# A change to a kernel

A Trainium2 kernel in raw Bass. Each change is traced through the code before it is run; then its result is given, and at the end why.

## The inputs

From the reference program:

~~~python
D_MODEL = 1024
BATCH = 1
SEQ = 256
DEPTH = 4
DEC_BATCH = 8
DEC_SEQ = 1
PAST_LEN = 1024
PAGE_SIZE = 128
N_MIXERS = 3
N_A = (DEPTH + 2) // 3
N_B = (DEPTH + 1) // 3
N_C = DEPTH // 3
EPS = 1e-6
F32 = jnp.float32
M_DINNER = 2 * D_MODEL
M_HEADDIM = 64
M_HEADS = M_DINNER // M_HEADDIM
M_GROUPS = 4
M_DSTATE = 128
M_CONV = 4
M_GN = M_GROUPS * M_DSTATE
M_CONV_DIM = M_DINNER + 2 * M_GN
M_PROJ = M_DINNER + M_CONV_DIM + M_HEADS
M_CHUNK = 128
N_HEADS = 16
HEAD_DIM = D_MODEL // N_HEADS
KV_HEADS = 4
HPG = N_HEADS // KV_HEADS
KV_DIM = KV_HEADS * HEAD_DIM
CMP_BLOCK = 32
CMP_STRIDE = 16
SEL_BLOCK = 64
SEL_TOPK = 16
WINDOW = 512
SEL_QBLK = 32
WIN_QBLK = 128
NSA_PROJ = N_HEADS * HEAD_DIM + 6 * KV_DIM + 3 * N_HEADS
SCALE = HEAD_DIM ** -0.5
REL_BUCKETS = 32
REL_MAX_DIST = 128
H_DK = 128
H_HEADS = D_MODEL // H_DK
H_DV = D_MODEL // H_HEADS
H_CHUNK = 32
MOE_GROUPS = 4
MOE_EPG = 4
MOE_EXPERTS = MOE_GROUPS * MOE_EPG
MOE_TOPK = 2
MOE_FF = 512
~~~

The reference program's inputs, by name, type and shape:

~~~text
x_prompt: float32 [1, 256, 1024]
x_sample: float32 [8, 1, 1024]
state_ssm: float32 [2, 8, 32, 64, 128]
state_conv: float32 [2, 8, 3, 3072]
cache_kv_cmp: float32 [1, 80, 128, 2, 4, 64]
cache_kv_sel: float32 [1, 80, 128, 2, 4, 64]
cache_kv_win: float32 [1, 8, 512, 2, 4, 64]
state_hgrn: float32 [1, 8, 8, 128, 128]
page_table: int32 [8, 8]
norm_g: float32 [4, 2, 1024]
rel_table: float32 [32, 16]
m_w_in: float32 [2, 1024, 5152]
m_conv_w: float32 [2, 4, 3072]
m_conv_b: float32 [2, 3072]
m_dt_bias: float32 [2, 32]
m_a_log: float32 [2, 32]
m_d: float32 [2, 32]
m_norm_g: float32 [2, 2048]
m_w_out: float32 [2, 2048, 1024]
n_w_in: float32 [1, 1024, 2608]
n_q_g: float32 [1, 64]
n_k_g: float32 [1, 3, 64]
n_cmp_pe: float32 [1, 2, 32, 64]
n_cmp_w1: float32 [1, 2, 2048, 64]
n_cmp_w2: float32 [1, 2, 64, 64]
n_w_out: float32 [1, 1024, 1024]
h_w_in: float32 [1, 1024, 4096]
h_lb: float32 [4, 1024]
h_norm_g: float32 [1, 128]
h_w_out: float32 [1, 1024, 1024]
moe_w_rg: float32 [4, 1024, 4]
moe_b_rg: float32 [4, 4]
moe_w_re: float32 [4, 1024, 16]
moe_b_re: float32 [4, 16]
moe_w1: float32 [4, 16, 1024, 512]
moe_w3: float32 [4, 16, 1024, 512]
moe_w2: float32 [4, 16, 512, 1024]
~~~

## The kernel

This version passes the check below. Parts that the changes do not touch are left out, as marked.

~~~python
import math
from contextlib import ExitStack, contextmanager
import numpy as np
import concourse.bass as bass
from concourse import mybir
ALU = mybir.AluOpType
ACT = mybir.ActivationFunctionType
AX = mybir.AxisListType
F32 = mybir.dt.float32
I32 = mybir.dt.int32
U32 = mybir.dt.uint32
D = 1024
LP = 256
NB = 8
T = LP + NB
KT = D // 128
# ... lines 17 to 20 left out
NCH = 24
# ... lines 22 to 32 left out
HC = 32
NHC = LP // HC
HBS = 4
# ... lines 36 to 41 stand in the diff
LATE = 10
QUEUE = SLOTS + LATE
PARTS_OF_PAIR = 12
FILLS = PARTS_OF_PAIR * NE // 2 // QUEUE
SLOT = 2048
EK = D // 128
# ... lines 48 to 53 left out
def constants():
# ... lines 55 to 80 left out
    c["slot_no"] = np.tile(np.arange(2 * CAP) - UNTAKEN * 1.0, (128, 1))
# ... lines 82 to 88 left out
    off, at = {}, 0
# ... lines 90 to 110 left out
class Count:
# ... lines 112 to 114 left out
    def one(self):
        self.n += self.step
        return self.sem, self.step
    def of(self, i, per, k):
        return self.sem, i * (per * self.step) + (self.start + k * self.step)
    def now(self):
        return self.sem, self.turn + self.n
    def at(self, k):
        return self.sem, self.start + k * self.step
# ... lines 124 to 131 left out
class Core:
    def __init__(self, nc, ctx):
        self.nc, self.ctx, self.counts, self.blocks = nc, ctx, {}, 0
        self.owned, self.spare, self.made = {}, {}, 0
        self.bank = [ctx.enter_context(nc.psum_tensor(f"bank{i}", [128, 512], F32)) for i in range(8)]
    def sb(self, name, shape, dt=F32, ctx=None):
        return (ctx or self.ctx).enter_context(self.nc.sbuf_tensor(name, shape, dt))
    def count(self, name, step=1):
        if name not in self.counts:
            self.counts[name] = Count(self.ctx.enter_context(self.nc.semaphore(name)), step)
        return self.counts[name]
    @contextmanager
    def own(self):
        def count(name, step=1, soft=False):
            if name not in self.owned:
                spare = self.spare.setdefault((step, soft), [])
                if spare:
                    c = spare.pop()
                else:
                    c = Count(self.ctx.enter_context(self.nc.semaphore(f"own_{self.made}")), step)
                    self.made += 1
                c.start, c.soft = c.n, soft
                self.owned[name] = c
            return self.owned[name]
# ... lines 156 to 171 left out
        self.core = core
# ... lines 173 to 207 left out
def build(nc, I, O):
    with ExitStack() as ctx:
        core = Core(nc, ctx)
        sb, count, bank = core.sb, core.count, core.bank
# ... lines 212 to 214 left out
        xT = sb("xT", [128, KT, T])
# ... lines 216 to 221 left out
        def cst(name):
            a, n = coff[name]
            return consts[:, a:a + n]
# ... lines 225 to 227 left out
        ident, ones = cst("ident"), cst("ones")
# ... lines 229 to 267 left out
            def link(ins):
                ins.then_inc(*c.one())
                eng.wait_ge(*c.now())
                return ins
# ... lines 272 to 378 left out
def ssd_layer(env, count, j, layer):
    (nc, core, I, O, W, cst, par, xT, uT, eps, scratch, linker, ident, ones, w_dt) = (
        env[k] for k in ("nc", "core", "I", "O", "W", "cst", "par", "xT", "uT", "eps", "scratch", "linker", "ident", "ones", "w_dt"))
    bank = core.bank
# ... lines 383 to 390 left out
    conv_begun, dec_added, conv_silu = count("conv_begun"), count("dec_added"), count("conv_silu")
# ... lines 392 to 411 left out
    x_squared, x_sums, x_root, u_done = count("x_squared"), count("x_sums"), count("x_root"), count("u_done")
# ... lines 413 to 424 left out
    with ExitStack() as st:
        def sb(name, shape, dt=F32):
            return core.sb(n + name, shape, dt, st)
# ... lines 428 to 460 left out
        with core.block() as block:
# ... lines 462 to 728 left out
            def _(act):
# ... lines 730 to 748 left out
                def scale(i):
# ... lines 750 to 866 left out
            def _(dve):
                env["scale_u"](layer)
                link = linker(dve, dt_dve)
                def conv(p):
# ... lines 871 to 873 left out
                    for k in (2, 1, 0):
                        s = 3 - k
                        ins = nc.vector.scalar_tensor_tensor(out=o[:, s:LP], in0=ps[:, 0:LP - s], scalar=par("conv_w", (j * NCH + c) * 4 + k),
# ... lines 877 to 880 left out
                    ins.then_inc(*tile_taken.one())
                def conv_dec(g):
                    a = CI + 4 * g if g < 2 else 4 * (g - 2)
                    dve.wait_ge(*tile_taken.at(4 * g + 4))
                    nc.vector.tensor_tensor(xbc[:, a:a + 4, LP:T], xbc[:, a:a + 4, LP:T], pre[:, a:a + 4], ALU.add).then_inc(*dec_added.one())
# ... lines 886 to 902 left out
                def sum_y(i):
                    dve.wait_ge(*h_read.at(i + 1))
                    nc.vector.tensor_reduce(ys[:, i], tmp[:, i % 2], AX.X, ALU.add).then_inc(*tmp_read.one())
                def weigh(u):
# ... lines 907 to 911 left out
                    for out, r in ((xdt, 0), (xdd, 32)):
                        ins = nc.vector.tensor_tensor(out[:, u % 2].rearrange("p (h d) -> p h d", h=8), src,
                                                      nat[:, u % 2, r + 8 * g:r + 8 * g + 8].rearrange("p (h o) -> p h o", o=1).to_broadcast([128, 8, 64]),
                                                      ALU.mult)
                    ins.then_inc(*x_weighed.one())
# ... lines 917 to 1015 left out
                for t in range(KT):
# ... lines 1017 to 1019 left out
                    nc.vector.tensor_tensor(xT[:, t], xT[:, t], part[t % 2], ALU.add).then_inc(*out_added.one())
# ... lines 1021 to 1023 left out
def moe(env, layer):
    (nc, core, I, O, W, cst, par, xT, uT, eps, scratch, linker, ident, ones) = (
        env[k] for k in ("nc", "core", "I", "O", "W", "cst", "par", "xT", "uT", "eps", "scratch", "linker", "ident", "ones"))
    count, bank = core.count, core.bank
    pe_done, act_done, dve_done = (count(n) for n in ("pe_done", "act_done", "dve_done"))
    n = f"e{layer}_"
    TT = 3
    tok0 = (T - 128, 0, 128)
    PAIR = 2 * CAP
    PAIRS = NE // 2
    FOUR = 4
    with ExitStack() as st:
        def sb(name, shape, dt=F32):
            return core.sb(n + name, shape, dt, st)
# ... lines 1038 to 1044 left out
        comb = sb("comb", [128, TT, 16])
        taken = sb("taken", [128, TT + 1, NE])
        row = sb("row", [128, TT * NE])
        most = sb("most", [128, 1])
        crowded = sb("crowded", [1, 1], mybir.dt.int32)
        u_nat = sb("u_nat", [128, TT, EK, 128])
# ... lines 1051 to 1057 stand in the diff
        halves = tuple((t, h) for t in range(TT) for h in range(2))
        mark = {}
        first = W.used
# ... lines 1061 to 1073 left out
        def in_room(at, shape):
            size = math.prod(shape[1:])
            names = "abcd"[:len(shape) - 1]
            flat = room[0:shape[0], at:at + size]
            return flat.rearrange(f"p ({' '.join(names)}) -> p {' '.join(names)}", **dict(zip(names, shape[1:])))
# ... lines 1079 to 1083 left out
        pos, base = sb("pos", [128, 2, NE]), sb("base", [128, TT, NE])
        held = sb("held", [128, 2, NE])
        spot, jump, bound = (sb(name, [128, 2, PAIRS]) for name in ("spot", "jump", "bound"))
        slot, weight = sb("slot", [128, TT, PAIRS]), sb("weight", [128, TT, PAIRS])
        from_prompt, from_last = sb("from_prompt", [128, 2, CAP]), sb("from_last", [128, 2, CAP], I32)
        xg = in_room(648, [128, EK, PAIR])
        sg = in_room(1672, [PAIR, FF])
# ... lines 1091 to 1105 stand in the diff
            _, full, _, parts, fills = place(number(p, key))
            return full.sem, 16 * parts * (fills + 1)
        def full_in(g, p, key):
# ... lines 1109 to 1116 left out
        gate_filled, up_filled, turned, down_filled = count("gate_filled"), count("up_filled"), count("turned"), count("down_filled")
        gathered, back_filled, weights_turned = count("gathered"), count("back_filled"), count("weights_turned")
        gate_ready, hT_ready, yg_ready, from_row_ready = count("gate_ready"), count("hT_ready"), count("yg_ready"), count("from_row_ready")
# ... lines 1120 to 1125 stand in the diff
        norms = [{name: count(f"{name}_{way}") for name in ("x_squared", "x_norm_step")} for way in ("gathered", "dense")]
        dense_total = {h_filled: 4 * NE, y_filled: 8 * NE, comb_turned: 1, silu_done: 4 * NE, h_used: 4 * NE + 2, weighted: 4 * NE + 2,
# ... lines 1128 to 1136 stand in the diff
            for c, total in (("x_squared", KT), ("x_norm_step", 4)):
                gathered_total[norms[0][c]] = dense_total[norms[1][c]] = total
        if layer == 3:
            for way, totals in zip(y_sent, (gathered_total, dense_total)):
                totals[way] = 16 * KT
        def store_y(act, sent, ended):
            for c in range(KT):
                act.wait_ge(*ended(c))
                act.dma_start(O["yT"][:, c], xT[:, c]).then_inc(*sent.one())
        def square_x(act, norm, b, ended):
            for c in range(KT):
# ... lines 1148 to 1150 left out
                nc.scalar.activation(x_sq[:, c], xT[:, c], ACT.Square).then_inc(*norm["x_squared"].one())
            act.wait_ge(*norm["x_norm_step"].at(1))
            nc.scalar.activation(x_rs[:], bank[b][:, 0:env["QT4"]], ACT.Sqrt, bias=eps[:, 0:1], scale=1.0 / D).then_inc(*norm["x_norm_step"].one())
        def sum_x(pe, norm, b):
            for c in range(KT):
                pe.wait_ge(*norm["x_squared"].at(c + 1))
                mm = env["sum_quarters"](b, c, x_sq[:, c])
            mm.then_inc(*norm["x_norm_step"].one())
            env["keep_warm"](ones, xT[:, 0], 2)
            pe.wait_ge(*norm["x_norm_step"].at(3))
            env["spread_quarters"](x_rs[:]).then_inc(*norm["x_norm_step"].one())
        def norm_x(dve, norm):
            dve.wait_ge(*norm["x_norm_step"].at(2))
            nc.vector.reciprocal(x_rs[:], x_rs[:]).then_inc(*norm["x_norm_step"].one())
        def only(norm, *names):
            return tuple(norm[name] for name in names) if layer < 3 else ()
        def stored(way):
            return (y_sent[way],) if layer == 3 else ()
        def leave(eng, totals, counts):
            for c in counts:
                eng.sem_inc(c.sem, totals[c])
        with core.block() as block:
# ... lines 1173 to 1183 left out
            def _(dve):
                link = linker(dve, dve_done)
                TTn = nc.vector.tensor_tensor
# ... lines 1187 to 1211 left out
                link(nc.vector.scalar_tensor_tensor(out=row[:], in0=taken[:, 0:TT].rearrange("p t e -> p (t e)"), scalar=-float(UNTAKEN),
                                                    in1=bank[0][:, 0:TT * NE], op0=ALU.mult, op1=ALU.add))
                first, second = slice(0, PAIRS), slice(PAIRS, NE)
                rows = row[:].rearrange("p (t e) -> p t e", t=TT)
                def rows_to_first(ready):
                    place_of = row[:].rearrange("p (t e q) -> p t e q", t=TT, e=2)[:, :, :, 0:1]
# ... lines 1218 to 1231 stand in the diff
                    link(nc.vector.tensor_scalar(base[:, 2], bank[0][:, TT * NE:(TT + 1) * NE], -float(UNTAKEN), None, ALU.add))
                    link(nc.vector.tensor_scalar(pos[:].rearrange("p t e -> p (t e)"), bank[0][:, NE:TT * NE], -float(UNTAKEN), None, ALU.add))
                def free_places(done):
                    link = linker(dve, done)
                    link(TTn(pos[:], pos[:], base[:, 0:2], ALU.subtract))
                    link(TTn(held[:], base[:, 1:3], base[:, 0:2], ALU.subtract))
                    link(TTn(spot[:], pos[:, :, first], pos[:, :, second], ALU.add))
# ... lines 1239 to 1241 left out
                    link(TTn(bound[:], base[:, 0:2, second], held[:, :, first], ALU.subtract))
                    link(nc.vector.scalar_tensor_tensor(out=bound[:], in0=spot[:], scalar=-float(CAP), in1=bound[:], op0=ALU.add, op1=ALU.is_ge))
                    link(TTn(bound[:], bound[:], held[:, :, second], ALU.mult))
                    link(TTn(spot[:], spot[:], jump[:], ALU.add))
                    link(TTn(spot[:], spot[:], bound[:], ALU.add))
                    link(TTn(jump[:], taken[:, 1:TT, first], taken[:, 1:TT, second], ALU.add))
                    link(nc.vector.scalar_tensor_tensor(out=spot[:], in0=jump[:], scalar=2.0 * UNTAKEN, in1=spot[:], op0=ALU.mult, op1=ALU.add))
# ... lines 1249 to 1260 stand in the diff
                                            places.to_broadcast([128, NE, NB]), ALU.is_equal).then_inc(*first_rows.one())
                def add_decode(h, p):
                    few = xg[:, 4 * h:4 * h + 4].rearrange("p k (e r) -> p k e r", e=2)[:, :, :, 0:NB]
                    decode = x_dec[:, 4 * h:4 * h + 4].rearrange("p k (e q) r -> p k e (q r)", e=2)[:, :, :, bass.ds(p * NB, NB)]
                    nc.vector.tensor_tensor(few, few, decode, ALU.add).then_inc(*xg_ready.one())
                def fill_first(h):
                    nc.vector.tensor_copy(xg[:, 4 * h:4 * h + 4], bank[X[h]][:].rearrange("p (k r) -> p k r", k=4)).then_inc(*xg_copied.one())
                    dve.wait_ge(*xg_copied.now())
                    add_decode(h, 0)
                def fill(p):
                    def spread(mask):
                        return mask[:].rearrange("p (o e) r -> p o (e r)", o=1).to_broadcast([128, 4, PAIR])
                    dve.wait_ge(*to_row_ready.now())
                    for h in range(2):
                        dve.wait_ge(*gathered.of(p, 2, 3 + h))
                        nc.vector.tensor_tensor(xg[:, 4 * h:4 * h + 4], bank[Y[h]][:].rearrange("p (k r) -> p k r", k=4), spread(from_prompt), ALU.mult) \
                            .then_inc(*xg_copied.one())
                    for h in range(2):
                        dve.wait_ge(*xg_copied.now())
                        nc.vector.tensor_copy(v[:, 0, 7:8], v[:, 0, 5:6])
                        nc.vector.copy_predicated(xg[:, 4 * h:4 * h + 4], spread(from_last), bank[X[h]][:].rearrange("p (k r) -> p k r", k=4)) \
                            .then_inc(*xg_copied.one())
                        dve.wait_ge(*xg_copied.now())
                        add_decode(h, p + 1)
                def rows_from(p):
                    nc.vector.tensor_tensor(w_row[:].rearrange("p t e r -> p t (e r)"), to_row[:, p % 2].rearrange("p t e r -> p t (e r)"),
                                            weight[:, :, bass.ds(p, 1)].to_broadcast([128, TT, PAIR]), ALU.mult).then_inc(*w_row_ready.one())
                    dve.wait_ge(*w_row_ready.now())
# ... lines 1289 to 1299 left out
                def pair(p, last):
# ... lines 1301 to 1304 left out
                    dve.wait_ge(*up_filled.of(p, 1, 1))
                    dve.sem_inc(*free_of(p, ("moe_w3", 1, 1)))
                    dve.wait_ge(*gate_ready.of(p, 1, 1))
# ... lines 1308 to 1331 stand in the diff
                def gathered_program():
                    for _ in range(4):
                        dve.sem_inc(*x_added.one())
                    for h in range(2):
                        dve.wait_ge(*dec_gathered.at(1 + h))
                        nc.vector.tensor_copy(x_dec[:, 4 * h:4 * h + 4].rearrange("p k e r -> p k (e r)"),
                                              bank[DEC[h]][:].rearrange("p (k c) -> p k c", k=4)).then_inc(*dec_kept.one())
                        dve.wait_ge(*dec_kept.at(1 + h))
                        dve.wait_ge(*gathered.at(1 + h))
                        fill_first(h)
                    combine(comb_done)
# ... lines 1343 to 1348 stand in the diff
                def gathered_end():
                    add_last()
                    if layer < 3:
                        norm_x(dve, norms[0])
                def dense_program():
# ... lines 1354 to 1363 left out
                    with dve.Fori(0, PAIRS // FOUR) as turn, weighted.each(turn, 8 * FOUR, PAIRS // FOUR), h_used.each(turn, 8 * FOUR, PAIRS // FOUR), \
                            y_used.each(turn, 16 * FOUR, PAIRS // FOUR):
                        for p, j in ((p, j) for p in range(FOUR) for j in range(2)):
                            cb = combb[:, bass.ds(turn * FOUR + (p + PAIRS * j), 1)].rearrange("p e t -> p (e t)")
                            for f in range(4):
                                dve.wait_ge(*silu_done.of(turn, 8 * FOUR, 8 * p + 4 * j + f + 1))
# ... lines 1370 to 1372 left out
                            for c in range(8):
                                dve.wait_ge(*y_filled.of(turn, 16 * FOUR, 16 * p + 8 * j + c + 1))
                                if c == 7:
                                    for h in range(2):
                                        dve.sem_inc(*free_of(p, ("moe_w2", h, j)))
# ... lines 1378 to 1384 stand in the diff
                link(nc.vector.tensor_scalar(crowded[:], most[0:1], CROWDED_FROM + 0.5, None, ALU.is_gt))
                mark["crowded"] = dve_done.now()
# ... lines 1387 to 1403 left out
            def _(pe):
# ... lines 1405 to 1415 left out
                nc.tensor.matmul(bank[0][:, 0:(TT + 1) * NE], cst("earlier"), at, start=True, stop=False)
# ... lines 1417 to 1420 left out
                nc.tensor.matmul(bank[1][:, NE:2 * NE], ones, at[:, 0:NE], start=False, stop=True, skip_group_check=True).then_inc(*pe_done.one())
# ... lines 1422 to 1439 left out
                def pair(p, last):
                    for h in range(2):
                        pe.wait_ge(*xg_ready.of(p, 2, h + 1))
                        for name, b in (("moe_w1", GATE), ("moe_w3", UP)):
                            for j in range(2):
                                pe.wait_ge(*full_at(p, (name, h, j)))
                            if h == 0:
                                pe.wait_ge(*x_added.at(4 * p + (1 if b == GATE else 2)))
                            for k in range(EK // 2):
                                for j in range(2):
# ... lines 1450 to 1452 left out
                                    if k == EK // 2 - 1 and not (h == 1 and j == 1):
# ... lines 1454 to 1456 left out
                    pe.wait_ge(*x_added.at(4 * p + 4))
                    if last:
                        pe.wait_ge(*w_row_ready.at(1))
# ... lines 1460 to 1484 stand in the diff
                    for f in range(EF):
                        mm = nc.tensor.transpose(bank[HT][:, PAIR * f:PAIR * f + PAIR], hg[:, f:FF:EF], ident)
# ... lines 1487 to 1489 left out
                    pe.wait_ge(*hT_ready.of(p, 1, 1))
# ... lines 1491 to 1500 left out
                    for f in range(2):
                        for c in range(2):
                            if f == 0 and not last:
                                pe.wait_ge(*xg_copied.of(p, 4, 3 + c))
# ... lines 1505 to 1507 left out
                    for c in range(2):
                        for f in (2, 3):
# ... lines 1510 to 1516 stand in the diff
                                for i in (2 * half, 2 * half + 1):
                                    pe.wait_ge(*x_added.at(4 * p + i + 1))
                                    for c in (2 * i, 2 * i + 1):
                                        o = LP * (c % 2) + 128 * (t - 1)
# ... lines 1521 to 1537 stand in the diff
                def gathered_program():
                    pe.wait_ge(*act_done.at(7))
                    gather_first(0)
                    gather_first(1)
                    for p in range(PAIRS - 1):
# ... lines 1543 to 1547 left out
                def dense_program():
# ... lines 1549 to 1559 left out
                    pe.wait_ge(*u_copied.at(EK))
                    with pe.Fori(0, PAIRS // FOUR) as turn, h_filled.each(turn, 8 * FOUR, PAIRS // FOUR), y_filled.each(turn, 16 * FOUR, PAIRS // FOUR):
                        for p, j in ((p, j) for p in range(FOUR) for j in range(2)):
# ... lines 1563 to 1565 left out
                            for f in range(4):
                                pe.wait_ge(*h_used.of(turn, 8 * FOUR, 8 * p + 4 * j + f + 1))
# ... lines 1568 to 1573 left out
                            pe.wait_ge(*h_used.of(turn, 8 * FOUR, 2 + 8 * p + 4 * j + 4))
                            for c in range(8):
                                pe.wait_ge(*y_used.of(turn, 16 * FOUR, 16 * p + 8 * j + c + 1))
# ... lines 1577 to 1601 left out
            def _(act):
                nc.scalar.activation(one(6), turned_logits[:, :, 32:33], ACT.Sqrt, bias=eps[:, 0:1], scale=1.0 / D).then_inc(*act_done.one())
                act.wait_ge(*mark["roots"])
                for q, (t, h) in enumerate(halves):
                    if q >= 2:
                        act.wait_ge(*pe_done.at(q - 1))
                    nc.scalar.activation(u_nat[:, t].rearrange("t k (c i) -> t c i k", c=KT)[:, 4 * h:4 * h + 4],
                                         bank[TURN[t][h]][:].rearrange("t (c i k) -> t c i k", c=4, k=EK), ACT.Copy,
                                         scale=v[:, t, 5:6]).then_inc(*act_done.one())
                act.wait_ge(*mark["exponents"])
                nc.scalar.activation(ex[:], ex[:], ACT.Exp).then_inc(*act_done.one())
# ... lines 1613 to 1624 stand in the diff
                        return
                    for c in range(2):
                        act.wait_ge(*down_filled.of(p, 2, c + 1))
# ... lines 1628 to 1637 stand in the diff
                    leave(act, dense_total, (silu_done, comb_spread, u_copied, *only(norms[1], "x_squared"), *stored(1)))
                def gathered_end():
                    for c in range(2):
                        act.wait_ge(*down_filled.of(PAIRS - 1, 2, c + 1))
                        if c == 1:
                            act.sem_inc(*free_of(PAIRS - 1, ("moe_w2", 1, 1)))
                        nc.scalar.activation(yg[:, 512 * c:512 * c + 512], bank[Y[c]][:], ACT.Copy).then_inc(*yg_ready.one())
# ... lines 1645 to 1648 left out
                def dense_program():
                    act.wait_ge(*combT_ready.at(2))
                    act.dma_start(d_comb, combT[:]).then_inc(*comb_spread.one())
                    for k in range(EK):
                        act.wait_ge(*u_turned.at(k + 1))
                        nc.scalar.activation(uT[:, k], bank[4 + k % 4][:, 0:T], ACT.Copy).then_inc(*u_copied.one())
                    act.wait_ge(*comb_spread.now())
                    act.dma_start(combb[:], d_comb.rearrange("(o e) t -> o e t", o=1).to_broadcast([128, NE, T])).then_inc(*comb_spread.one())
                    with act.Fori(0, PAIRS // FOUR) as turn, silu_done.each(turn, 8 * FOUR, PAIRS // FOUR):
                        for p, j in ((p, j) for p in range(FOUR) for j in range(2)):
                            for f in range(4):
                                act.wait_ge(*h_filled.of(turn, 8 * FOUR, 8 * p + 4 * j + f + 1))
# ... lines 1661 to 1664 left out
                                act.wait_ge(*weighted.of(turn, 8 * FOUR, 8 * p + 4 * j + f + 1))
                                nc.scalar.activation(sl[:, f % 2], bank[f % 2][:, 0:T], ACT.Silu).then_inc(*silu_done.one())
                    if layer < 3:
# ... lines 1668 to 1674 stand in the diff
                act.br_lt(is_crowded, 1, on_true=usual, on_false=rare)
                with nc.body(usual, valid_engines=[mybir.EngineType.Activation]):
                    gathered_program()
# ... lines 1678 to 1689 left out
def nsa_layer(env, count):
    (nc, core, I, O, W, cst, par, xT, uT, eps, scratch, linker, ident, ones) = (
        env[k] for k in ("nc", "core", "I", "O", "W", "cst", "par", "xT", "uT", "eps", "scratch", "linker", "ident", "ones"))
    shared, bank = core.count, core.bank
# ... lines 1694 to 1715 left out
        count(n) for n in ("vrep_done", "kcp_done", "q_turned", "c_filled", "c_dve", "c_exped", "c_turned", "c_kept"))
# ... lines 1717 to 1722 left out
    with ExitStack() as layer:
        def sb(name, shape, dt=F32, ctx=layer):
            return core.sb("n_" + name, shape, dt, ctx)
# ... lines 1726 to 1748 left out
        with ExitStack() as st:
# ... lines 1750 to 1779 left out
            def load_pages(eng, cache, b, dst, loaded, cols, waits):
# ... lines 1781 to 1785 left out
                for k, v in enumerate(numbers):
                    eng.dma_start(dst[:, k:k + 1], cache[bass.ds(v, 1), :, cols].rearrange("n p c -> p n c")).then_inc(*loaded.one())
# ... lines 1788 to 1800 left out
            def load_part(eng, n):
                b, half = seq_of(n), n // (2 * NB)
# ... lines 1803 to 1828 left out
            with core.block() as block:
# ... lines 1830 to 2319 left out
                def _(act):
# ... lines 2321 to 2335 left out
                    def half(k):
# ... lines 2337 to 2399 left out
        with ExitStack() as st:
# ... lines 2401 to 2404 left out
            with core.block() as block:
# ... lines 2406 to 2513 left out
                def _(act):
                    def exps(u):
                        t = UNITS[u // 2][0]
                        act.wait_ge(*added.at(4 * u + 4))
                        for g2 in range(2):
                            for h in range(2):
                                sh = s[:, u % 4, g2, h, 0:128 * (t + 1)]
                                k = 2 * g2 + h
                                ins = nc.scalar.activation(sh, sh, ACT.Exp, bias=stt[:, u % 4, 0, k:k + 1], accum_out=stt[:, u % 4, 1, k:k + 1])
# ... lines 2523 to 2551 left out
        x_gained, x_squared, x_sums, lg_kept = count("x_gained"), count("x_squared"), count("x_sums"), count("lg_kept")
# ... lines 2553 to 2605 left out
def hgrn_layer(env, count, layer):
    (nc, core, I, O, W, cst, par, xT, uT, eps, scratch, linker, ident, ones) = (
        env[k] for k in ("nc", "core", "I", "O", "W", "cst", "par", "xT", "uT", "eps", "scratch", "linker", "ident", "ones"))
    bank = core.bank
# ... lines 2610 to 2629 left out
    x_squared, x_sums, x_root, u_done = count("x_squared"), count("x_sums"), count("x_root"), count("u_done")
# ... lines 2631 to 2635 left out
    with ExitStack() as st:
        def sb(name, shape, dt=F32):
            return core.sb("h_" + name, shape, dt, st)
# ... lines 2639 to 2660 left out
        with core.block() as block:
# ... lines 2662 to 2892 left out
            def _(act):
# ... lines 2894 to 2899 left out
                def scale(b):
# ... lines 2901 to 3003 left out
            def _(dve):
# ... lines 3005 to 3034 left out
                bound = linker(dve, lb_dve)
# ... lines 3036 to 3195 left out
    I = {k: nc.dram_tensor("in_" + k, a.shape, mybir.dt.from_np(a.dtype), kind="ExternalInput").ap() for k, a in arrays.items()}
# ... lines 3197 to 3200 left out
~~~

## The check

Each version is built for the chip and then run in the instruction-level simulator with its race detector on. The run must end, and the outputs must be finite and agree with the reference within bounds. A version can fail by a data race, a semaphore race, a deadlock, NaN or inf, wrong values, a read of memory that it has not written, or a refusal by the build. The simulator fills memory that was never written with NaN and refuses most reads of bytes that still belong to an earlier tile.

## Change 1, to the kernel above

~~~diff
--- before.py
+++ after.py
@@ -36,6 +36,7 @@
 NE = 16
 FF = 512
 CAP = 64
+LEAST = 1e-30
 UNTAKEN = 1000
 CROWDED_FROM = CAP
 SLOTS = 6
@@ -1051,7 +1052,7 @@
         to_row = sb("to_row", [128, 2, TT, 2, CAP])
         to_first = sb("to_first", [128, NE, NB])
         room = sb("room", [128, 6280])
-        turner, dec_to, dec_sum = sb("turner", [128, 128 + 2 * PAIRS]), sb("dec_to", [128, PAIRS, 32]), sb("dec_sum", [128, D // 4])
+        facing, dec_w = sb("facing", [128, 2, 2, CAP]), sb("dec_w", [128, NB])
         def one(c):
             return v[:, :, c:c + 1]
         turned_logits = bank[1][:, 0:64 * TT].rearrange("p (t c) -> p t c", t=TT)
@@ -1091,15 +1092,14 @@
         hg = in_room(2184, [PAIR, FF])
         hT = in_room(2696, [128, EF, PAIR])
         yg = in_room(3208, [PAIR, D])
-        x_dec = in_room(4232, [128, EK, NE, NB])
-        turns, yg_dec, yg_far = in_room(0, [PAIR, 320]), in_room(1672, [PAIR, D]), in_room(5256, [PAIR, D])
-        BACK = 128 + 2 * PAIRS
+        collect = in_room(4232, [NE * NB, D])
+        x_dec = u_nat[:, 0].rearrange("p k (e r) -> p k e r", e=NE)
+        turns, slot_weight = in_room(0, [PAIR, 2, 128]), in_room(256, [PAIR, 2])
+        yg_dec, yg_far = in_room(1672, [PAIR, D]), in_room(5256, [PAIR, D])
         def back_to(t):
-            return turns[:, BACK * (t - 1):BACK * (t - 1) + 128]
-        def weight_in(t, p):
-            a = BACK * (t - 1) + 128 + PAIRS * (t - 1) + p
-            return turns[:, a:a + 1]
-        back_dec = turns[:, 2 * BACK:2 * BACK + 32]
+            return turns[:, t - 1]
+        def weight_in(t):
+            return slot_weight[:, t - 1:t]
         GATE, UP, HT, SPARE, Y, X = 0, 1, 2, 3, (4, 5), (6, 7)
         DEC, TURN = (HT, SPARE), ((HT, SPARE), X, Y)
         def full_at(p, key):
@@ -1120,6 +1120,7 @@
         hg_ready, xg_ready, x_added, w_row_ready = count("hg_ready"), count("xg_ready"), count("x_added"), count("w_row_ready")
         to_row_ready, first_rows, comb_done = count("to_row_ready"), count("first_rows"), count("comb_done")
         dec_made, dec_added = count("dec_made"), count("dec_added")
+        dec_turned, dec_sent = count("dec_turned"), count("dec_sent", 16)
         dec_gathered, dec_kept, xg_copied = count("dec_gathered"), count("dec_kept"), count("xg_copied")
         comb_made = count("comb_made")
         y_sent = [count("out_sent", 16), count("misc_dma", 16)]
@@ -1128,9 +1129,9 @@
                        y_used: 8 * NE + 4, combT_ready: 2, comb_spread: 32, u_turned: EK, u_copied: EK, comb_made: 6}
         gathered_total = {gate_filled: PAIRS, up_filled: PAIRS, turned: PAIRS, down_filled: 2 * PAIRS, gathered: 2 * PAIRS,
                           back_filled: 4 * (PAIRS - 1) + KT, weights_turned: PAIRS, gate_ready: PAIRS, hT_ready: PAIRS,
-                          yg_ready: 6 * (PAIRS - 1) + 2, dec_made: PAIRS, dec_added: PAIRS,
-                          from_row_ready: PAIRS, hg_ready: PAIRS, xg_ready: 2 * PAIRS, x_added: 4 + 4 * (PAIRS - 1) + KT, w_row_ready: 1,
-                          to_row_ready: 1 + 3 * (PAIRS - 1), comb_done: 6 + 16 + 5, dec_kept: 2, xg_copied: 2 + 4 * (PAIRS - 1)}
+                          yg_ready: 6 * (PAIRS - 1) + 2, dec_made: 1, dec_added: 1, dec_turned: 1, dec_sent: 16 * 2 * (PAIRS - 1),
+                          from_row_ready: 2 * (PAIRS - 1) + 1, hg_ready: PAIRS, xg_ready: 2 * PAIRS, x_added: 4 + 4 * (PAIRS - 1) + KT, w_row_ready: 1,
+                          to_row_ready: 2 + 4 * (PAIRS - 2) + 3, comb_done: 6 + 16 + 3, dec_kept: 3, xg_copied: 2 + 4 * (PAIRS - 1)}
         if layer < 3:
             x_sq = u_nat[:].rearrange("p t k i -> p (t k i)")[:, 0:KT * T].rearrange("p (k t) -> p k t", k=KT)
             x_rs = sb("x_rs", [128, env["QT4"]])
@@ -1218,14 +1219,20 @@
                     nc.vector.tensor_tensor(to_row[:, 1], cst("slot_no")[:, 0:CAP].rearrange("p (a b r) -> p a b r", a=1, b=1).to_broadcast([128, TT, 2, CAP]),
                                             place_of.to_broadcast([128, TT, 2, CAP]), ALU.is_equal).then_inc(*ready.one())
                 def rows_to(p):
-                    nc.vector.tensor_tensor(to_row[:, p % 2].rearrange("p t e r -> p t (e r)"), cst("slot_no").rearrange("p (o r) -> p o r", o=1).to_broadcast([128, TT, PAIR]),
-                                            slot[:, :, bass.ds(p, 1)].to_broadcast([128, TT, PAIR]), ALU.is_equal).then_inc(*to_row_ready.one())
+                    a = 0 if p == PAIRS - 1 else 1
+                    nc.vector.tensor_tensor(to_row[:, p % 2, a:TT].rearrange("p t e r -> p t (e r)"),
+                                            cst("slot_no").rearrange("p (o r) -> p o r", o=1).to_broadcast([128, TT - a, PAIR]),
+                                            slot[:, a:TT, bass.ds(p, 1)].to_broadcast([128, TT - a, PAIR]), ALU.is_equal).then_inc(*to_row_ready.one())
                     if p == 0:
                         return
                     numbers = cst("slot_no")[:, 0:CAP].rearrange("p (o r) -> p o r", o=1).to_broadcast([128, 2, CAP])
                     for mask, k in ((from_prompt, 0), (from_last, 1)):
                         bound = base[:, k].rearrange("p (e q) -> p e q", e=2)[:, :, bass.ds(p, 1)].to_broadcast([128, 2, CAP])
                         nc.vector.tensor_tensor(mask[:], numbers, bound, ALU.is_ge).then_inc(*to_row_ready.one())
+                def face(p):
+                    dve.wait_ge(*to_row_ready.now())
+                    nc.vector.tensor_tensor(facing[:].rearrange("p t e r -> p t (e r)"), to_row[:, p % 2, 1:TT].rearrange("p t e r -> p t (e r)"),
+                                            bound[:, :, bass.ds(p, 1)].to_broadcast([128, 2, PAIR]), ALU.mult).then_inc(*to_row_ready.one())
                 def save_places():
                     dve.wait_ge(*pe_done.at(6))
                     link(nc.vector.tensor_scalar(base[:, 0:2].rearrange("p t e -> p (t e)"), bank[1][:, 0:2 * NE], -float(UNTAKEN), None, ALU.add))
@@ -1249,12 +1256,9 @@
                     link(nc.vector.scalar_tensor_tensor(out=slot[:], in0=rows[:, :, second], scalar=float(CAP), in1=rows[:, :, first], op0=ALU.add, op1=ALU.min))
                     link(TTn(slot[:, 1:TT], slot[:, 1:TT], spot[:], ALU.min))
                     link(TTn(weight[:], comb[:, :, first], comb[:, :, second], ALU.add))
-                    link(nc.vector.tensor_copy(turner[:, 0:128], ident))
-                    link(nc.vector.tensor_copy(turner[:, 128:128 + PAIRS], weight[:, 1]))
-                    link(nc.vector.tensor_copy(turner[:, 128 + PAIRS:], weight[:, 2]))
-                    link(nc.vector.memset(dec_to[:], 0.0))
-                    link(TTn(dec_to[:, :, 0:NB], ident[:, 128 - NB:128].rearrange("p (o b) -> p o b", o=1).to_broadcast([128, PAIRS, NB]),
-                             weight[:, 0].rearrange("p (a o) -> p a o", o=1).to_broadcast([128, PAIRS, NB]), ALU.mult))
+                    link(nc.vector.tensor_scalar(jump[:], jump[:], -1.0, None, ALU.add))
+                    link(nc.vector.scalar_tensor_tensor(out=bound[:], in0=weight[:, 1:TT], scalar=LEAST, in1=jump[:], op0=ALU.max, op1=ALU.add))
+                    link(TTn(to_first[:], to_first[:], comb[:, 0].rearrange("p (e o) -> p e o", o=1).to_broadcast([128, NE, NB]), ALU.mult))
                 def first_places():
                     places = row[:, 0:NE].rearrange("p (e o) -> p e o", o=1)
                     nc.vector.tensor_tensor(to_first[:], cst("slot_no")[:, 0:NB].rearrange("p (o r) -> p o r", o=1).to_broadcast([128, NE, NB]),
@@ -1308,24 +1312,23 @@
                     nc.vector.tensor_tensor(hg[:], sg[:], bank[UP][:], ALU.mult).then_inc(*hg_ready.one())
                     if not last:
                         fill(p)
+                        dve.wait_ge(*weights_turned.of(p, 1, 1))
+                        if p == 0:
+                            nc.vector.tensor_copy(dec_w[:], bank[SPARE][:, 384 - NB:384]).then_inc(*dec_turned.one())
+                        facing_slots = bank[SPARE][:, 0:2 * 128].rearrange("p (t i) -> p t i", t=2)
+                        nc.vector.tensor_scalar(turns[:], facing_slots, 0.0, None, ALU.not_equal).then_inc(*from_row_ready.one())
+                        nc.vector.tensor_reduce(slot_weight[:], facing_slots, AX.X, ALU.max).then_inc(*from_row_ready.one())
+                        if p + 1 < PAIRS - 1:
+                            face(p + 1)
                         for i, b in enumerate((GATE, UP, HT, SPARE)):
                             dve.wait_ge(*back_filled.at(4 * p + i + 1))
                             nc.vector.tensor_tensor(xT[:, 2 * i:2 * i + 2, 0:LP], xT[:, 2 * i:2 * i + 2, 0:LP], bank[b][:].rearrange("p (c t) -> p c t", c=2),
                                                     ALU.add).then_inc(*x_added.one())
-                        dve.wait_ge(*dec_made.at(p + 1))
-                        made = bank[Y[0]][:, 0:D // 4]
-                        if p == 0:
-                            nc.vector.tensor_copy(dec_sum[:], made).then_inc(*dec_added.one())
-                        else:
-                            dve.wait_ge(*dec_added.at(p))
-                            nc.vector.tensor_tensor(dec_sum[:], dec_sum[:], made, ALU.add).then_inc(*dec_added.one())
                 def add_last():
-                    dve.wait_ge(*dec_made.at(PAIRS))
-                    last_tokens = xT[:, :, LP:T].rearrange("p (g h) b -> p h g b", h=2)
-                    for h in range(2):
-                        ins = nc.vector.tensor_tensor(last_tokens[:, h], last_tokens[:, h], bank[X[0]][:, 32 * h:32 * h + 32].rearrange("p (g b) -> p g b", g=4), ALU.add)
-                    ins.then_inc(*dec_added.one())
-                    dve.wait_ge(*dec_added.at(PAIRS))
+                    dve.wait_ge(*dec_made.at(1))
+                    nc.vector.tensor_tensor(xT[:, :, LP:T], xT[:, :, LP:T], bank[X[0]][:, 0:KT * NB].rearrange("p (c b) -> p c b", c=KT), ALU.add) \
+                        .then_inc(*dec_added.one())
+                    dve.wait_ge(*dec_added.at(1))
                     for c in range(KT):
                         dve.wait_ge(*back_filled.at(4 * (PAIRS - 1) + c + 1))
                         nc.vector.tensor_tensor(xT[:, c], xT[:, c], bank[(GATE, UP, HT, SPARE)[c % 4]][:, 0:T], ALU.add).then_inc(*x_added.one())
@@ -1343,6 +1346,8 @@
                     free_places(comb_done)
                     dve.wait_ge(*comb_done.now())
                     rows_to(0)
+                    face(0)
+                    nc.vector.memset(collect[:], 0.0).then_inc(*dec_kept.one())
                     for p in range(PAIRS):
                         pair(p, p == PAIRS - 1)
                     leave(dve, dense_total, (h_used, weighted, y_used, combT_ready, comb_made, *only(norms[1], "x_norm_step")))
@@ -1378,7 +1383,7 @@
                                 nc.vector.tensor_tensor(xT[:, c], xT[:, c], bank[4 + c % 4][:, 0:T], ALU.add).then_inc(*y_used.one())
                     if layer < 3:
                         norm_x(dve, norms[1])
-                    leave(dve, gathered_total, (hg_ready, xg_ready, x_added, w_row_ready, to_row_ready, comb_done, dec_added, dec_kept, xg_copied, *only(norms[0], "x_norm_step")))
+                    leave(dve, gathered_total, (hg_ready, xg_ready, x_added, w_row_ready, to_row_ready, comb_done, dec_added, dec_turned, dec_kept, xg_copied, *only(norms[0], "x_norm_step")))
                 first_places()
                 rows_to_first(first_rows)
                 link(nc.vector.tensor_reduce(most[:], bank[0][:, TT * NE:(TT + 1) * NE], AX.X, ALU.max))
@@ -1460,25 +1465,23 @@
                         for t in range(TT):
                             mm = nc.tensor.transpose(bank[SPARE][:, tok0[t]:tok0[t] + 128], w_row[:, t].rearrange("p e r -> p (e r)"), ident)
                     else:
+                        pe.wait_ge(*to_row_ready.at(4 * p + 2))
                         if p == 0:
-                            pe.wait_ge(*comb_done.at(6 + 16 + 5))
-                        pe.wait_ge(*to_row_ready.at(3 * p + 1))
-                        for t in (1, 2):
-                            nc.tensor.matmul(bank[SPARE][:, BACK * (t - 1):BACK * t], to_row[:, p % 2, t].rearrange("p e r -> p (e r)"), turner[:],
-                                             start=True, stop=True)
-                        mm = nc.tensor.matmul(bank[SPARE][:, 2 * BACK:2 * BACK + 32], to_row[:, p % 2, 0].rearrange("p e r -> p (e r)"), dec_to[:, p],
-                                              start=True, stop=True)
+                            pe.wait_ge(*comb_done.at(6 + 16 + 3))
+                            nc.tensor.transpose(bank[SPARE][:, 256:384], to_first[:].rearrange("p e r -> p (e r)"), ident)
+                        for t in range(2):
+                            mm = nc.tensor.transpose(bank[SPARE][:, 128 * t:128 * t + 128], facing[:, t].rearrange("p e r -> p (e r)"), ident)
                     mm.then_inc(*weights_turned.one())
                     if last:
-                        pe.wait_ge(*dec_added.at(PAIRS - 1))
-                        for h in range(2):
-                            mm = nc.tensor.matmul(bank[X[0]][:, 32 * h:32 * h + 32], dec_sum[:, 128 * h:128 * h + 128],
-                                                  ident.rearrange("p (g r) -> p g r", g=4)[:, :, 0:NB], start=True, stop=True)
+                        pe.wait_ge(*dec_turned.at(1))
+                        pe.wait_ge(*dec_sent.at(2 * (PAIRS - 1)))
+                        for c in range(KT):
+                            mm = nc.tensor.matmul(bank[X[0]][:, NB * c:NB * c + NB], collect[:, 128 * c:128 * c + 128], dec_w[:], start=True, stop=True)
                         mm.then_inc(*dec_made.one())
                     else:
-                        pe.wait_ge(*to_row_ready.at(3 * p + 2))
+                        pe.wait_ge(*to_row_ready.at(4 * p + 3))
                         if p:
-                            pe.wait_ge(*dec_added.at(p))
+                            pe.wait_ge(*yg_ready.at(6 * p))
                         gather(p + 1, 0)
                     pe.wait_ge(*hg_ready.of(p, 1, 1))
                     pe.wait_ge(*x_added.at(4 * p + 3))
@@ -1510,7 +1513,7 @@
                             mm = down(f, c)
                         mm.then_inc(*down_filled.one())
                     if not last:
-                        pe.wait_ge(*from_row_ready.at(p + 1))
+                        pe.wait_ge(*from_row_ready.at(2 * p + 1))
                         for half in range(2):
                             for k, (t, rows) in enumerate(((1, yg), (2, yg_far))):
                                 pe.wait_ge(*yg_ready.at(6 * p + 3 * half + k + 1))
@@ -1521,17 +1524,12 @@
                                         mm = nc.tensor.transpose(bank[(GATE, UP, HT, SPARE)[i]][:, o:o + 128], rows[:, 128 * c:128 * c + 128], back_to(t))
                                     if k:
                                         mm.then_inc(*back_filled.one())
-                        pe.wait_ge(*yg_ready.at(6 * p + 6))
-                        for g in range(4):
-                            mm = nc.tensor.matmul(bank[Y[0]][32 * g:32 * g + 32, 0:D // 4], back_dec, yg_dec[:, D // 4 * g:D // 4 * g + D // 4],
-                                                  start=True, stop=True)
-                        mm.then_inc(*dec_made.one())
                         return
                     for c in range(KT):
                         if c % 4 == 0:
                             pe.wait_ge(*yg_ready.at(6 * p + 1 + c // 4))
                         if c == 0:
-                            pe.wait_ge(*from_row_ready.at(p + 1))
+                            pe.wait_ge(*from_row_ready.at(2 * p + 1))
                         pe.wait_ge(*x_added.at(4 * p + c + 1))
                         nc.tensor.matmul(bank[(GATE, UP, HT, SPARE)[c % 4]][:, 0:T], yg[:, 128 * c:128 * c + 128],
                                          from_row[:], start=True, stop=True).then_inc(*back_filled.one())
@@ -1613,12 +1611,12 @@
                 def pair(p, last):
                     act.wait_ge(*gate_filled.of(p, 1, 1))
                     act.sem_inc(*free_of(p, ("moe_w1", 1, 1)))
+                    if p:
+                        act.wait_ge(*dec_sent.at(2 * p))
                     nc.scalar.activation(sg[:], bank[GATE][:], ACT.Silu).then_inc(*gate_ready.one())
-                    act.wait_ge(*weights_turned.of(p, 1, 1))
                     if last:
+                        act.wait_ge(*weights_turned.of(p, 1, 1))
                         nc.scalar.activation(from_row[:], bank[SPARE][:, 0:T], ACT.Copy).then_inc(*from_row_ready.one())
-                    else:
-                        nc.scalar.activation(turns[:], bank[SPARE][:, 0:320], ACT.Copy).then_inc(*from_row_ready.one())
                     act.wait_ge(*turned.of(p, 1, 1))
                     nc.scalar.activation(hT[:], bank[HT][:].rearrange("p (f r) -> p f r", f=EF), ACT.Copy).then_inc(*hT_ready.one())
                     if last:
@@ -1628,10 +1626,15 @@
                         if c == 1:
                             act.sem_inc(*free_of(p, ("moe_w2", 1, 1)))
                         half = slice(512 * c, 512 * c + 512)
-                        act.wait_ge(*from_row_ready.at(p + 1))
-                        nc.scalar.activation(yg[:, half], bank[Y[c]][:], ACT.Copy, scale=weight_in(1, p)).then_inc(*yg_ready.one())
-                        nc.scalar.activation(yg_far[:, half], bank[Y[c]][:], ACT.Copy, scale=weight_in(2, p)).then_inc(*yg_ready.one())
+                        act.wait_ge(*from_row_ready.at(2 * p + 2))
+                        nc.scalar.activation(yg[:, half], bank[Y[c]][:], ACT.Copy, scale=weight_in(1)).then_inc(*yg_ready.one())
+                        nc.scalar.activation(yg_far[:, half], bank[Y[c]][:], ACT.Copy, scale=weight_in(2)).then_inc(*yg_ready.one())
                         nc.scalar.activation(yg_dec[:, half], bank[Y[c]][:], ACT.Copy).then_inc(*yg_ready.one())
+                    act.wait_ge(*yg_ready.now())
+                    act.wait_ge(*dec_kept.at(3))
+                    for j in range(2):
+                        e = p + PAIRS * j
+                        act.dma_start(collect[NB * e:NB * e + NB], yg_dec[CAP * j:CAP * j + NB]).then_inc(*dec_sent.one())
                 def gathered_program():
                     for p in range(PAIRS):
                         pair(p, p == PAIRS - 1)
@@ -1668,7 +1671,7 @@
                         square_x(act, norms[1], 1, lambda c: y_used.at(4 + KT * (NE - 1) + c + 1))
                     else:
                         store_y(act, y_sent[1], lambda c: y_used.at(4 + KT * (NE - 1) + c + 1))
-                    leave(act, gathered_total, (gate_ready, hT_ready, yg_ready, from_row_ready, *only(norms[0], "x_squared"), *stored(0)))
+                    leave(act, gathered_total, (gate_ready, hT_ready, yg_ready, from_row_ready, dec_sent, *only(norms[0], "x_squared"), *stored(0)))
                 act.wait_ge(*mark["crowded"])
                 is_crowded = act.value_load(crowded[0:1, 0:1], min_val=0, max_val=1)
                 usual, rare, end, after = (f"{n}act_{way}" for way in ("usual", "rare", "end", "after"))
~~~

### Trace

1. Hunks in order.
 - `LEAST` is added.
 - `turner`, `dec_to` and `dec_sum` give way to `facing` [128,2,2,64] and `dec_w` [128,8].
 - `x_dec` moves from room 4232 onto `u_nat[:, 0]`. `collect` takes room 4232..5256. `turns` is room 0..256 and `slot_weight` is 256..258.
 - New counts are `dec_turned` and `dec_sent` (step 16), with changed totals.
 - `rows_to` skips tile 0 except for p=7, and `face` is added.
 - The tail of `free_places` changes.
 - DVE `pair` and `add_last` are rewritten, and a memset of `collect` is added.
 - PE transposes `facing` and `to_first`, does the final decode matmuls from `collect`, and gets new waits.
 - ACT loses the `turns` copy and gains `dec_sent` waits and two DMAs per pair.

2. Space: 256 + 8 columns are added and 144 + 256 + 256 removed, so it shrinks. `collect` ends at 5256, where `yg_far` starts. `turns` previously reached 320.

3. Does `x_dec` over `u_nat[:, 0]` destroy data still needed? The shape is 8 x 128 = 8 x 16 x 8. The copy of half h waits for `dec_gathered.at(1 + h)`, and bank `DEC[h]` holds the four k of that half. The half-1 gather would read k 4..7, disjoint from the first copy. The gather body is left out. Decode rows are added separately by `add_decode`, and prompt tiles arrive through the two masks, so a tile-0 read there would count decode twice. `x_sq` also lies over `u_nat`, but it is written after `x_added` increments that follow the last `add_decode` on DVE. Closed on the printed lines.

4. `comb_done`: five tail links become three (`jump`, `bound`, `to_first`), and PE waits for 6+16+3 = 25, the last one. The in-place write of `to_first` follows DVE's waits on both `dec_gathered` values, so its PE reader has finished.

5. Are the values right? For a taken token `jump` is 1, so `bound` = max(w, 1e-30) + 0. For an untaken one it is -1 + 1e-30 = -1. `facing` therefore has a nonzero wherever `to_row` has a one. After transposition [slot, token], `not_equal 0` restores the permutation. The max over 128 tokens gives w for a taken slot, and max(-1, 0) = 0 for a free one. The local `bound` in `rows_to` does not shadow the tile in `face`, because it belongs to another function.

6. `to_row_ready` by hand. `rows_to(0)` makes 1 and `face(0)` 2. The `rows_to(1)` call site is in left-out lines, before `fill(0)`, and makes 3, 4, 5; `face(1)` makes 6. At p=6, `face(6)` made 26 and `rows_to(7)` makes 27..29. PE waits at 4p+2: 2, 6, 26. It waits at 4p+3: 3, 7, 27. The total 2+24+3 = 29 agrees.
 `face(p+1)` overwrites `facing` after DVE has passed `weights_turned` of p, so PE's reads are done.

7. `from_row_ready`: DVE gives 2 per pair for 7 pairs, then ACT gives the fifteenth. ACT has itself waited for 14 at p=6, so two producers cannot exchange places. PE's 2p+1 is 1, 3, 13, then 15. ACT's 2p+2 is 2, 4, 14.

8. Bank SPARE (3). PE writes it, then DVE reads it three times at p=0. PE's back transposes into SPARE wait only for 2p+1, while the `slot_weight` reduce may still be reading. Could they collide? Every back transpose first waits for `yg_ready.at(6p + 1)` or more, and ACT makes that value only after 2p+2. Closed. The `dec_w` copy precedes both in DVE order. At p=0 the earlier `DEC[1]` read precedes `xg_ready` 2, which PE has waited for.

9. `turns` and `slot_weight` are rewritten at p+1. DVE has by then waited for `back_filled` 4p+4, whose last transposes needed `yg_ready` 6p+5, the final use of a weight by ACT. Both readers are finished.

10. Removing `dec_added.at(p)` from PE: the gather of p+1 writes Y and X banks. `yg_ready.at(6p)` says all six ACT reads of Y for pair p-1 are complete; X and Y reads by DVE sit before `xg_ready`, waited for at the start of the pair.

11. `yg_dec` (1672..2696) overlaps `sg` and `hg`. ACT waits for its own `yg_ready.now()` before the DMAs, so completed data is sent. At p it waits for `dec_sent.at(2p)` before `sg`: 32 at p=1, 192 at p=6, 224 at p=7. Exactly 2p DMAs have been issued by then, so early partial increments of a later DMA cannot fill the count, the hazard the Trainium skill describes on its DMA page. `hg` on DVE waits for `gate_ready`, which follows. The gathered total is 16*2*7 = 224.

12. `collect`: the memset gives `dec_kept` 3, ACT waits for it, the DMAs write rows 8e..8e+8 for e=p and p+8, and PE waits for 224. Rows of experts 7 and 15 stay zero, and those experts reach decode tokens through `w_row`, made from `to_row`, whose tile 0 `rows_to(7)` does write with a=0. Source rows 64j..64j+8 match `add_decode`'s slots. `dec_w` is columns 376..384, the tile-0 tokens 120..127, which are decode tokens since tile 0 starts at 136. Output [128, 8] per c matches `xT[:, c, LP:T]`. `X[0]` was last read in `fill(6)`, before `xg_ready` of 7. The eight matmuls use disjoint columns, each a complete group, so clearing written bits harms none.

13. Deadlock? PE does weights, gather, turning, second gather, down. DVE does `hg`, `fill`, then the weight reads. ACT needs those only after down. `fill(p)` needs only gathers, which do not need ACT's `yg` of p. `face(p+1)` comes before the `back_filled` wait. No cycle. Totals match: `dec_kept` 3 has three increments, and `dec_turned` 1, `dec_made` 1 and `dec_added` 1 have one increment each. PE's leave list is left out.

14. Legality: each new DVE op has at most one PSUM input; `not_equal`, max and mult are written to SBUF. The PE transposes are fp32 into PSUM. The DMAs are SBUF to SBUF. No build fault is visible.

15. No fault emerges. The riskiest access is the SPARE reduce against the back transposes, closed by ACT's `act.wait_ge(*from_row_ready.at(2 * p + 2))` ahead of `yg_ready`. The remaining doubt lies in left-out gather lines. The forecast is a pass.

Verdict before the run: it passes the check (chance of passing: 83 in 100).

### Result

The version passed the check. It also gave the right result on a Trainium2 chip.

## Why change 1 passed

A near version failed with a data race:

~~~text
PsumBankConflict: PSUM bank conflict (core 0): DVE READ(bank3) and the earlier Activation READ(bank3) both use PSUM bank 3, partitions 0-31, and nothing orders them: the earlier instruction is Activation instruction #376 and engine DVE is only synchronized with Activation instructions through #375.
Prior Instruction I-5952 : ACT Activation wait:S[weights_turned]>=1 out=[dt.float32@e0_dec_w_set:[[8, 128], [1, 8]]] in=[dt.float32@bank3_set+376:[[512, 128], [1, 8]], 0, 1, 0] func=ActivationFunctionType.Copy  update:S[dec_turned]++1
[cut]
~~~

From that version to this one:

~~~diff
--- before.py
+++ after.py
@@ -1314,4 +1314,6 @@
                         fill(p)
                         dve.wait_ge(*weights_turned.of(p, 1, 1))
+                        if p == 0:
+                            nc.vector.tensor_copy(dec_w[:], bank[SPARE][:, 384 - NB:384]).then_inc(*dec_turned.one())
                         facing_slots = bank[SPARE][:, 0:2 * 128].rearrange("p (t i) -> p t i", t=2)
                         nc.vector.tensor_scalar(turns[:], facing_slots, 0.0, None, ALU.not_equal).then_inc(*from_row_ready.one())
@@ -1382,5 +1384,5 @@
                     if layer < 3:
                         norm_x(dve, norms[1])
-                    leave(dve, gathered_total, (hg_ready, xg_ready, x_added, w_row_ready, to_row_ready, comb_done, dec_added, dec_kept, xg_copied, *only(norms[0], "x_norm_step")))
+                    leave(dve, gathered_total, (hg_ready, xg_ready, x_added, w_row_ready, to_row_ready, comb_done, dec_added, dec_turned, dec_kept, xg_copied, *only(norms[0], "x_norm_step")))
                 first_places()
                 rows_to_first(first_rows)
@@ -1613,9 +1615,7 @@
                         act.wait_ge(*dec_sent.at(2 * p))
                     nc.scalar.activation(sg[:], bank[GATE][:], ACT.Silu).then_inc(*gate_ready.one())
-                    act.wait_ge(*weights_turned.of(p, 1, 1))
                     if last:
+                        act.wait_ge(*weights_turned.of(p, 1, 1))
                         nc.scalar.activation(from_row[:], bank[SPARE][:, 0:T], ACT.Copy).then_inc(*from_row_ready.one())
-                    elif p == 0:
-                        nc.scalar.activation(dec_w[:], bank[SPARE][:, 384 - NB:384], ACT.Copy).then_inc(*dec_turned.one())
                     act.wait_ge(*turned.of(p, 1, 1))
                     nc.scalar.activation(hT[:], bank[HT][:].rearrange("p (f r) -> p f r", f=EF), ACT.Copy).then_inc(*hT_ready.one())
@@ -1672,5 +1672,5 @@
                     else:
                         store_y(act, y_sent[1], lambda c: y_used.at(4 + KT * (NE - 1) + c + 1))
-                    leave(act, gathered_total, (gate_ready, hT_ready, yg_ready, from_row_ready, dec_turned, dec_sent, *only(norms[0], "x_squared"), *stored(0)))
+                    leave(act, gathered_total, (gate_ready, hT_ready, yg_ready, from_row_ready, dec_sent, *only(norms[0], "x_squared"), *stored(0)))
                 act.wait_ge(*mark["crowded"])
                 is_crowded = act.value_load(crowded[0:1, 0:1], min_val=0, max_val=1)
~~~

The place most easily broken is PSUM bank 3 (`SPARE`) after `weights_turned`. At p = 0 PE leaves three transposes there: facing slots in columns 0 to 255 and first rows in 256 to 383. Three reads follow: `dec_w`, `turns` and `slot_weight`.

In the near version ACT made the first, `nc.scalar.activation(dec_w[:], bank[SPARE][:, 384 - NB:384], ...)`, while DVE made the other two. Both engines waited only for `weights_turned`, so nothing ordered them. The message names exactly this: a DVE READ of bank 3 against Activation I-5952, whose input is `bank3_set+376`, updating `dec_turned`. The PSUM skill page gives the rule: two engines in one bank and quadrant collide, reads against reads and disjoint columns included.

Here `nc.vector.tensor_copy(dec_w[:], bank[SPARE][:, 384 - NB:384])` stands on DVE before the other two, so all three reads share one engine. PE's `dec_turned.at(1)` now follows DVE's increment, and the `dec_turned` entry moves to DVE's `leave` list.

The next writer of bank 3, PE's back transposes, first waits for `yg_ready.at(6p + 1)` or more. ACT makes that only after `act.wait_ge(*from_row_ready.at(2 * p + 2))`, which the `slot_weight` reduce, the last reader, completes. The version passed the simulator and was right on the chip.

The trace in hindsight. Step 8 decided it: it puts all three SPARE reads on DVE ("reads it three times at p=0") and closes the next PE write through `from_row_ready` 2p+2. It does not say outright that an ACT read beside DVE's would collide.

The recount agrees: `to_row_ready` 2 + 24 + 3 = 29, `from_row_ready` 14 + 1 = 15, `dec_sent` 16 · 2 · 7 = 224, `comb_done` 25, collect 4232 + 1024 = 5256.

Steps 3 and 6 rested on left-out lines: the gather body, and the place where `rows_to(p + 1)` is called. Step 10's placement of the X and Y reads and step 13's order on PE also lean partly on unprinted lines. The pass settles these doubts for the simulator, and the chip's right result agrees.

To carry over. When a change lets a second or third instruction read a PSUM bank after one matmul or transpose, check which engine issues each read: two engines waiting on the same producer semaphore still collide in that bank and quadrant, even on disjoint columns.
